# A change to a kernel

A Trainium2 kernel in raw Bass. Each change is traced through the code before it is run; then its result is given, and at the end why.

## The inputs

From the reference program:

~~~python
D_MODEL = 1024
BATCH = 1
SEQ = 256
DEPTH = 2
GRID_W = 64
CTX_LEN = 256
HEAD_DIM = 64
ATT_WIDTH = D_MODEL // 2
ML_WIDTH = D_MODEL // 4
POOL_WIDTH = D_MODEL - ATT_WIDTH - ML_WIDTH
MIX_WIDTH = ATT_WIDTH + ML_WIDTH + POOL_WIDTH
ATT_HEADS = ATT_WIDTH // HEAD_DIM
ATT_KV_HEADS = ATT_HEADS // 4
KV_WIDTH = ATT_KV_HEADS * HEAD_DIM
ML_HEADS = ML_WIDTH // HEAD_DIM
POOL_WINDOWS = (2, 4, 8, 16)
POOL_GROUPS = len(POOL_WINDOWS)
POOL_GROUP_DIM = POOL_WIDTH // POOL_GROUPS
N_GATES = 4 * ML_HEADS
IN_SPLITS = (ATT_WIDTH, KV_WIDTH, KV_WIDTH, ML_WIDTH, ML_WIDTH, ML_WIDTH, ML_WIDTH, N_GATES, POOL_WIDTH)
IN_WIDTH = sum(IN_SPLITS)
IN_OFFSETS = tuple(int(o) for o in np.cumsum(IN_SPLITS)[:-1])
D_FF = -(-8 * D_MODEL // (3 * 256)) * 256
Q_BLOCK = 128
CHUNK = 128
ROPE_THETA = 10000.0
EPS = 1e-6
F32 = jnp.float32
DEPTH_2 = 1
NORM_EPS = 1e-6
D_FF_2 = 2816
ATTN_HEAD_DIM = 64
ATTN_HEADS_PER_GROUP = 4
ATTN_GROUPS = ((128, 1), (512, 4), (2048, 16))
def setup_inputs(seed=0):
    out = dict(first_inputs(seed))
    for name, value in second_inputs(seed + 1).items():
        if name != "x":
            out[name + "_2"] = value
    return out
def setup_inputs(seed=0):
    import zlib
    import numpy as np
    out = dict(_drawn_inputs(seed))
    spreads = {}
    factors = {'q_norm': 8.0,
     'k_norm': 8.0,
     'ml_norm': 7.679,
     'gate_bias_2': 4.885,
     'rwkv_w2_2': 8.0,
     'rwkv_a0_2': 4.299,
     'rwkv_a2_2': 4.651,
     'rwkv_k_k_2': 5.367,
     'rwkv_k_a_2': 3.812,
     'rwkv_ln_w_2': 4.188,
     'rwkv_ln_b_2': 8.0,
     'ffn2_norm_2': 3.095}
    for name, (base, spread) in spreads.items():
        noise = np.random.default_rng([zlib.crc32(name.encode()), seed]).standard_normal(out[name].shape)
        drawn = base * np.exp(spread * noise) if base else spread * noise
        out[name] = jnp.asarray(drawn.astype(out[name].dtype))
    for name, factor in factors.items():
        out[name] = (out[name] * factor).astype(out[name].dtype)
    return out
~~~

## The kernel

This version passes the check below. Parts that the changes do not touch are left out, as marked.

~~~python
from contextlib import ExitStack
import numpy as np
import concourse.bass as bass
from concourse import mybir
F32 = mybir.dt.float32
F32R = mybir.dt.float32r
ALU = mybir.AluOpType
ACT = mybir.ActivationFunctionType
AX = mybir.AxisListType.X
P = 128
D = 1024
KT = D // P
T = 256
TA = 2 * T
# ... lines 15 to 28 left out
UNIT = 2048
# ... lines 30 to 32 left out
AQ, MQ, MO, MK, AK, FM_TILES = 0, 4, 6, 8, 10, 11
# ... lines 34 to 37 left out
def constant_table():
# ... lines 39 to 81 left out
    band = np.zeros((T, 4, T))
    for g, w in enumerate(POOL_WINDOWS):
        lo, hi = np.maximum(t - w // 2, 0), np.minimum(t + w // 2, T)
        s = t[:, None]
        band[:, g] = ((s >= lo) & (s < hi)) / (hi - lo).astype(f32)[None] - (s == t[None])
# ... lines 87 to 95 stand in the diff
    s, t = i[:, None] % CHUNK, np.arange(CHUNK)[None]
    c["gram"] = np.concatenate([s <= t, s < t, s <= t, s < t], 1) * 1.0
    c["eye64"] = (s == t) * 1.0
    lev, levT = [], []
    for l in range(LEVELS):
        b = 1 << l
        low = (s // (2 * b) == t // (2 * b)) & (s % (2 * b) >= b) & (t % (2 * b) < b)
        lev.append(low)
# ... lines 104 to 111 left out
    at, out = 0, {}
# ... lines 113 to 116 left out
CONSTS = constant_table()
COMMON = ("ident", "ones", "blockones", "fold")
BLOCK1 = ("rot1", "cos1", "sin1", "tri0", "tri1", "band", "sel")
BLOCK2 = tuple(k for k in CONSTS if k not in COMMON + BLOCK1)
CONST_AT, COMMON_N = column_map([(k, CONSTS[k].shape[1]) for k in COMMON])
# ... lines 122 to 141 left out
for _l in range(DEPTH):
# ... lines 143 to 153 left out
FM_ORDER = [(MK, True), (MQ, False), (AQ, False), (AQ + 2, False), (AK, True), (MO, False)]
FILL_FROM = 2
# ... lines 156 to 158 left out
    for i, (tile, full) in list(enumerate(FM_ORDER))[FILL_FROM:]:
# ... lines 160 to 180 left out
UNITS, FIRST_OF_KIND = [], {}
# ... lines 182 to 194 left out
for _i in range(ADA_FIRST):
    load_next("ada0", _i)
for _l in range(DEPTH):
    load_all(f"tma{_l}")
    for _i in range(FILL_FROM):
        load_next(f"fm{_l}", _i)
    for _n in range(-1, STEPS):
        for _x, (_p, _i) in enumerate(FILL_UNITS):
# ... lines 203 to 209 left out
        for _i in range(_f):
# ... lines 211 to 214 left out
        for _i in range(len(COLUMNS[f"down{_l}_{_x}"])):
# ... lines 216 to 220 left out
for _n, _, _ in PHASES[[n for n, _, _ in PHASES].index("up2_0"):]:
# ... lines 222 to 225 left out
GROUPS, FIRST_GROUP = [], {}
def groups(name, n, banks, act, dve, at=None):
    FIRST_GROUP[name] = len(GROUPS)
    for x in range(n):
        bank = (GROUPS[-1][0] + GROUPS[-1][1]) % 4 if GROUPS else 0
        bank += -bank % banks
        GROUPS.append((bank % 4 if at is None else at[x % len(at)], banks, act, dve))
def ffn_groups(r):
    n = TA if r == 0 else T
    for x, f in enumerate(FFN_PARTS[r]):
        groups(f"up{r}_{x}", f, 2 * n // 512, 1, 1)
        groups(f"down{r}_{x}", KT, 1, 0, 1)
FILL_BANKS = (5, 6)
for _l in range(DEPTH):
# ... lines 240 to 246 stand in the diff
ffn_groups(2)
for _i in range(6):
    groups(f"qk_{_i}", 1, 1, 1 - _i % 2, _i % 2)
FIRST_GROUP["qk"] = FIRST_GROUP["qk_0"]
groups("v", 2, 2, 1, 1)
groups("rkv", 14, 1, 1, 1, (0, 1))
groups("attn_up", 4, 1, 0, 1)
groups("rwkv_out", 4, 1, 0, 1)
groups("w_o", KT, 1, 0, 1)
ffn_groups(3)
ACT_EMPTIED = np.cumsum([g[2] for g in GROUPS]).tolist()
DVE_EMPTIED = np.cumsum([g[3] for g in GROUPS]).tolist()
BEFORE = [max([x for x in range(g) if GROUPS[x][0] < GROUPS[g][0] + GROUPS[g][1] and GROUPS[g][0] < GROUPS[x][0] + GROUPS[x][1]],
              default=None) for g in range(len(GROUPS))]
# ... lines 261 to 266 left out
for _u in SPLIT_UNITS:
    _n, _i = UNITS[_u][:2]
# ... lines 269 to 280 left out
    elif _n[:2] == "fm":
        _l = int(_n[2])
        _end = max(fill_group(_l, x) for x, p in enumerate(FILL[_l]) if p[:2] == ("fm", _i))
    elif _n[:3] == "tmb":
        _l = int(_n[3])
        _end = fill_group(_l, len(FILL[_l]) - 1) if _i else None
    elif _n == "attn_up":
        _end = FIRST_GROUP[_n] + 3
    else:
        _end = FIRST_GROUP[_n] + _i
# ... lines 291 to 293 left out
SLOT, HAD = [], []
_last = [None] * (W_SLOTS + 1)
for _s, _u in enumerate(SPLIT_UNITS):
# ... lines 297 to 302 stand in the diff
    HAD.append(_last[_slot])
    _last[_slot] = _s
NORMS = [(0, TA), (0, TA), (0, TA), (T, T)] + [(T, T)] * 5
# ... lines 306 to 309 left out
class Chain:
    def __init__(self, eng, sem):
        self.eng, self.sem, self.n = eng, sem, 0
    def __call__(self, ins):
        ins.then_inc(self.sem, 1)
        self.n += 1
        self.eng.wait_ge(self.sem, self.n)
def build(nc, dram, out):
    ctx = ExitStack()
    with ctx:
        def sb(name, *shape):
            return ctx.enter_context(nc.sbuf_tensor(name, [P, *shape], F32))
        def sem(name):
# ... lines 323 to 328 stand in the diff
        scl = [sb(f"scl{x}", 2, KT, 2) for x in range(DEPTH)]
        eps_col = sb("eps_col", 4)
        late_gain, late_root = sb("late_gain", KT), sb("late_root", KT)
        AREA = 37888
        W_N = W_SLOTS * 2 * UNIT
        FIXED = AREA - 3 * TA - TA - 2 * TA
        PROJ, TM_AT = W_N, W_N + FM_TILES * TA
        H_IN = TM_AT + 4 * TM
        FREE = H_IN + 2 * KT * TA
# ... lines 338 to 344 left out
        assert FREE + 8096 <= AREA - 2 * TA and HIDDEN + 2 * FT * T <= FIXED and FREE2 + 3072 + 1824 <= FIXED
        def over(name, at, shape, dtype=F32R):
            with ExitStack() as room:
                if at:
                    room.enter_context(nc.sbuf_tensor(f"below_{name}", [P, at], F32))
                return room.enter_context(nc.sbuf_tensor(name, [P, *shape], dtype))
# ... lines 351 to 356 stand in the diff
        hidden_both = over("hidden_both", HIDDEN, [max(FFN_PARTS[0]), 2, TA])
        hidden_lat = over("hidden_lat", HIDDEN, [FT, 2, T])
        h_mix = over("h_mix", H_MIX, [KT, 2, T])
        attn = over("attn", ATTN, [2, 2, T])
        y_out = over("y_out", H_MIX, [KT, 2, T])
        merged = over("merged", FREE2, [KT, 2, T])
        work = sb("work", AREA)
        ps = ctx.enter_context(nc.psum_tensor("ps", [P, 8, 512], F32))
        def K(name):
            at, n = CONST_AT[name]
            return const[:, at:at + n]
        def C(name, j=0, n=1, rows=slice(0, P)):
# ... lines 369 to 381 left out
        proj = work[:, PROJ:TM_AT].rearrange("p (m t) -> p m t", t=TA)
        tm = work[:, TM_AT:H_IN].rearrange("p (k c) -> p k c", c=TM)
        par_in, const_in, first_in, x_in, second_in, lora2_in = (sem(f"{x}_in") for x in ("par", "const", "first", "x", "second", "lora2"))
        loaded = [sem(f"loaded{j}") for j in range(RING)]
        raw_done, unit_done = sem("raw_done"), sem("unit_done")
        w_high, w_low = sem("w_high"), sem("w_low")
        group_done, act_emptied, dve_emptied = sem("group_done"), sem("act_emptied"), sem("dve_emptied")
        chains = {e: sem(f"{e}_chain") for e in ("act", "dve", "pool")}
        stored = sem("stored")
# ... lines 391 to 404 left out
        def raw_unit(eng, x):
            u = RAW_UNITS[x]
            eng.wait_ge(loaded[u % RING], 16 * (u // RING + 1))
            return ring[:, u % RING, :]
        split_upto = {"act": 0, "dve": 0}
        def act_split(act, upto):
            while split_upto["act"] < min(upto, len(SPLIT_UNITS)):
# ... lines 412 to 415 left out
                if HAD[s] is not None:
                    kind, count = RELEASE[HAD[s]]
                    act.wait_ge(group_done if kind == "group" else unit_done, count)
                act.activation(slots[SLOT[s]][:, 0, 0:cols], ring[:, u % RING, 0:cols], ACT.Copy).then_inc(w_high, 1)
                split_upto["act"] += 1
        def dve_split(dve, upto):
            while split_upto["dve"] < min(upto, len(SPLIT_UNITS)):
# ... lines 423 to 426 left out
                dve.tensor_tensor(slots[SLOT[s]][:, 1, 0:cols], ring[:, u % RING, 0:cols], slots[SLOT[s]][:, 0, 0:cols],
                                  ALU.subtract).then_inc(w_low, 1)
# ... lines 429 to 446 left out
        def pe_residual(pe, phase, h, c0, n, kt, norm=None, order=None):
            s0, g0 = FIRST_OF_KIND[phase], FIRST_GROUP[phase]
            order = order or list(range(kt))
            for m in range(KT):
                bank = pe_group(pe, g0 + m)
                for x, k in enumerate(order):
# ... lines 453 to 457 left out
                    if x == kt - 1:
                        mm.then_inc(group_done, 1)
# ... lines 460 to 463 left out
        def dve_residual(dve, phase, c0, n, gates, norm=None):
            s0, g0 = FIRST_OF_KIND[phase], FIRST_GROUP[phase]
            kt = FFN_PARTS[int(phase[4])][int(phase[6])] if phase[:4] == "down" else KT
            for m in range(KT):
                dve_split(dve, s0 + ((m + 1) * kt - 1) // TPU + 1 + AHEAD)
                bank = GROUPS[g0 + m][0]
                dve.wait_ge(group_done, g0 + m + 1)
# ... lines 471 to 483 left out
        def act_residual(act, phase, c0, n, norm=None):
            s0, g0 = FIRST_OF_KIND[phase], FIRST_GROUP[phase]
            kt = FFN_PARTS[int(phase[4])][int(phase[6])] if phase[:4] == "down" else KT
            for m in range(KT):
                act_split(act, s0 + ((m + 1) * kt - 1) // TPU + 1 + AHEAD)
                if norm is not None:
# ... lines 490 to 493 left out
                    if norm in LATE:
                        act.activation(h_lat[:, m, 0, :], xT[:, m, T:TA], ACT.Copy, scale=gain_of(norm, m)).then_inc(h_high, 1)
        norm_sq, norm_add, norm_sum, norm_rt, norm_x = (sem(f"norm_{x}") for x in ("sq", "add", "sum", "rt", "x"))
        h_high, h_low = sem("h_high"), sem("h_low")
        x_ready = sem("x_ready")
# ... lines 499 to 520 left out
        def pe_square_sums(pe, r):
# ... lines 522 to 525 left out
            pe.matmul(ps[:, 5, 0:n], K("ones"), square[:, square_at(KT - 1), 0:n], start=False, stop=True).then_inc(norm_sum, 1)
# ... lines 527 to 538 left out
        def dve_norm(dve, r, dst, scale, low=None, before=None):
# ... lines 540 to 545 left out
            for m in range(KT + 1):
# ... lines 547 to 550 left out
                if m >= 1 and low is not None:
                    h, shift = low
                    for x, (lo, hi) in enumerate(norm_pieces(r)):
                        dve.wait_ge(h_high, H_DONE[r] + (m - 1) * per + x + 1)
                        src, high, o = dst(m - 1, lo, hi), h[:, m - 1, 0, lo:hi], h[:, m - 1, 1, lo:hi]
# ... lines 556 to 575 left out
        def dve_late_low(dve, norm, m):
            dve.wait_ge(h_high, H_DONE[LATE[norm]] + m + 1)
            dve.scalar_tensor_tensor(out=h_lat[:, m, 1, :], in0=xT[:, m, T:TA], scalar=gain_of(norm, m), in1=h_lat[:, m, 0, :],
                                     op0=ALU.mult, op1=ALU.subtract).then_inc(h_low, 1)
        late_v, late_rt, up_scaled = sem("late_v"), sem("late_rt"), sem("up_scaled")
# ... lines 581 to 615 left out
        h_gated = sem("h_gated")
        def hidden_done(r, x, f):
            return sum(FT for y in range(r)) + sum(FFN_PARTS[r][:x]) + f
        def pe_ffn(pe, r, norm, next_norm):
            hidden, h, n, c0 = ffn_operands(r)
            for x, f in enumerate(FFN_PARTS[r]):
                up = f"up{r}_{x}"
                for i in range(f):
# ... lines 624 to 634 left out
                    mm.then_inc(group_done, 1)
# ... lines 636 to 650 left out
        def act_ffn(act, r, next_norm):
            _, _, n, c0 = ffn_operands(r)
            for x, f in enumerate(FFN_PARTS[r]):
                up = f"up{r}_{x}"
                for i in range(f):
                    g = FIRST_GROUP[up] + i
                    act_split(act, FIRST_OF_KIND[up] + i + 1 + AHEAD)
                    act.wait_ge(group_done, g + 1)
# ... lines 659 to 672 left out
        def dve_ffn(dve, r, gates, next_norm):
            hidden, _, n, c0 = ffn_operands(r)
            for x, f in enumerate(FFN_PARTS[r]):
                up = f"up{r}_{x}"
                for i in range(f):
# ... lines 678 to 680 left out
                    if x and i == 0:
                        dve.wait_ge(group_done, g + 1)
                    if r >= 2:
                        if i == 0:
                            dve_late_root(dve, {2: 4, 3: 7}[r])
                        dve.wait_ge(group_done, g + 1)
# ... lines 687 to 693 left out
                    dve.tensor_tensor(hidden[:, i, 1, :], t, hidden[:, i, 0, :], ALU.subtract).then_inc(h_gated, 1)
# ... lines 695 to 697 left out
        cond_ready, ada_rows, ada_cols = (sem(f"ada_{x}") for x in ("cond", "rows", "cols"))
# ... lines 699 to 706 left out
        def ada_row(x):
            return (stage_buf if x < ADA_UNITS else square)[:, x % 2, 0:ADA_COLS]
# ... lines 709 to 715 stand in the diff
            act.activation(ada_row(x), ps[:, bank, 0:ADA_COLS], ACT.Copy).then_inc(ada_rows, 1)
        def pe_ada(pe):
# ... lines 718 to 754 left out
        p_in = [sem(f"p_in{b}") for b in range(2)]
        p_acc, p_taken = sem("p_acc"), sem("p_taken")
# ... lines 757 to 802 left out
        def unit_tokens(layer, full):
            return (0, TA) if full or layer < DEPTH - 1 else (T, T)
        def fm_out(layer, i, m):
            _, n = unit_tokens(layer, FM_ORDER[i][1])
            bank = GROUPS[FIRST_GROUP[f"fm{layer}_{i}"]][0]
            return ps[:, bank + m, 0:n] if n == TA else ps[:, bank, m * n:(m + 1) * n]
        def pe_project(pe, layer):
# ... lines 810 to 822 left out
            mm.then_inc(group_done, 1)
            for i, (tile, full) in enumerate(FM_ORDER[:FILL_FROM]):
# ... lines 825 to 828 left out
                for m in range(2):
                    for k in range(KT):
                        mm = weight_tile(pe, fm_out(layer, i, m), s, (m * KT + k) * P, P, h_in[:, k, 0, c0:c0 + n],
# ... lines 832 to 834 left out
                mm.then_inc(group_done, 1)
            if layer == DEPTH - 1:
                pe.wait_ge(ml_abs, layer + 1)
                for x in range(EARLY):
                    pe_fill(pe, layer, x)
            pe_gate_columns(pe, layer)
# ... lines 841 to 846 stand in the diff
            eng.wait_ge(group_done, g + 1)
            bank = GROUPS[g][0] + 2 * me
            half = tm[:, 2 * me:2 * me + 2, :]
            copy(half[:, :, MG:AV], ps[:, bank:bank + 2, MG - 4:AV - 4])
            for tt in range(2):
                ins = copy(half[:, tt, MV:MG].rearrange("p (h c) -> p h c", h=4)[:, :, 0:HD],
                           ps[:, bank + tt, 0:4 * HD].rearrange("p (h c) -> p h c", h=4))
            ins.then_inc(mine, 1)
            split(eng, s0 + 2 + (me == 0))
            gate_rows(eng, layer)
# ... lines 857 to 870 stand in the diff
            return FIRST_OF_KIND[f"fm{layer}"] + FILL_FROM + sum(fill_split_step(layer, x) <= step for x in range(len(FILL_UNITS)))
        def pe_fill(pe, layer, x):
            phase, i, m, k0, k1, at, done = FILL[layer][x]
            s, g = FIRST_OF_KIND[f"{phase}{layer}"] + i, fill_group(layer, x)
            bank = GROUPS[g][0]
# ... lines 876 to 878 left out
            for k in range(k0, k1):
                if phase == "fm":
                    c0, n = unit_tokens(layer, FM_ORDER[i][1])
# ... lines 882 to 887 left out
            if done:
                mm.then_inc(group_done, 1)
# ... lines 890 to 893 left out
        def act_fill_pieces(act, layer, pieces):
            for x in pieces:
# ... lines 896 to 899 left out
                act.wait_ge(group_done, g + 1)
# ... lines 901 to 914 left out
        qk_ss, qk_rot, qk_r, qk_rt, qk_kb, qk_bc, qk_k = (sem(f"qk_{x}") for x in ("ss", "rot", "r", "rt", "kb", "bc", "k"))
# ... lines 916 to 938 left out
        def pe_qk_tile(pe, layer, step):
# ... lines 940 to 945 left out
            pe.matmul(ps[:, 4, 0:T], rot_gain[x // 4], proj[:, tile, T:TA], start=True, stop=True).then_inc(qk_rot, 1)
# ... lines 947 to 989 left out
        def dve_keys(dve, layer):
            dve.wait_ge(qk_bc, layer + 1)
            dve.wait_ge(qk_r, 5 * layer + 5)
            dve.tensor_tensor(proj[:, AK, :], proj[:, AK, :], ps[:, 4, :], ALU.mult).then_inc(qk_k, 1)
        at_s, at_max, at_exp, at_p, at_t, at_pt, at_o, at_high, at_out = (
            sem(f"at_{x}") for x in ("scores", "max", "exp", "probs", "turned", "probsT", "o", "high", "out"))
# ... lines 996 to 1001 left out
        def pe_attention(pe, layer):
# ... lines 1003 to 1006 left out
            for i in range(n + 2):
                if i == 1:
                    pe.wait_ge(pl_low, layer + 1)
                if i < n:
                    if i >= 2:
                        pe.wait_ge(at_exp, base + 2 * i - 2)
                    for x in (2 * i, 2 * i + 1):
                        qt, j, b, nk = units[x]
                        pe.matmul(ps[:, score_bank(x), 0:nk], proj[64 * b:64 * b + 64, AQ + j, qt * P:(qt + 1) * P],
                                  proj[64 * b:64 * b + 64, AK, 0:nk], start=True, stop=True).then_inc(at_s, 1)
# ... lines 1017 to 1042 left out
        def act_attention(act, layer):
            units, base = attention_units(layer), AT_BASE[layer]
            n = len(units)
            for i in range(n + 5):
# ... lines 1047 to 1057 left out
                if 2 <= i < n + 2:
# ... lines 1059 to 1063 left out
                    act.activation(probsT[x % 4][:, 0:nk], ps[:, 6 + x % 2, 0:nk], ACT.Copy).then_inc(at_pt, 1)
                if i >= 5 and units[i - 5][2] == 1:
# ... lines 1066 to 1068 left out
                    act.activation(mix[:, j, 0, qt * P:(qt + 1) * P], ps[:, (x // 2) % 2, 0:P], ACT.Copy).then_inc(at_high, 1)
        def dve_attention(dve, layer):
            units, base = attention_units(layer), AT_BASE[layer]
            n = len(units)
            for i in range(n + 6):
# ... lines 1074 to 1091 left out
                if i >= 6 and units[i - 6][2] == 1:
# ... lines 1093 to 1095 left out
                    dve.tensor_tensor(mix[:, j, 1, qt * P:(qt + 1) * P], ps[:, (x // 2) % 2, 0:P],
                                      mix[:, j, 0, qt * P:(qt + 1) * P], ALU.subtract).then_inc(at_out, 1)
        pl_mean, pl_in, pl_y, pl_high, pl_low = (sem(f"pl_{x}") for x in ("mean", "in", "y", "high", "low"))
# ... lines 1099 to 1132 left out
        def dve_pool_mix(dve, layer):
            c0, n = unit_tokens(layer, False)
            dve.wait_ge(pl_high, layer + 1)
            for g in range(2):
                ins = dve.scalar_tensor_tensor(out=mix[:, 6 + g, 1, c0:c0 + n], in0=ps[:, 5 + g, 0:n],
                                               scalar=C(f"pool_scale{layer}", g), in1=mix[:, 6 + g, 0, c0:c0 + n],
                                               op0=ALU.mult, op1=ALU.subtract)
            ins.then_inc(pl_low, 1)
        ml_t, ml_abs, ml_ln, ml_rows, ml_cols, ml_enm = (
            sem(f"ml_{x}") for x in ("gates_t", "abs", "ln", "rows", "cols", "enm"))
        ml_nb, ml_nbs, ml_s, ml_z, ml_e, ml_ez, ml_p, ml_num, ml_h = (
            sem(f"ml_{x}") for x in ("nb", "nb_sb", "s", "z", "e", "masked", "p", "num", "h"))
        ml_sq, ml_hn, ml_hT = (sem(f"ml_{x}") for x in ("sq", "hn", "hT"))
        ml_cols_taken = sem("ml_cols_taken")
        ma = Area(2 * 2 * UNIT, W_N)
        pbuf = ma(8 * TA).rearrange("p (s d t) -> p s d t", s=4, d=2)
        hsum = pbuf[:, 0].rearrange("p d (t h v) -> p (d t) h v", h=4, v=64)
        vones = tm[:, :, MV:MG].rearrange("p t (h c) -> p t h c", h=4)
        ma = Area(FREE, AREA - 2 * TA)
# ... lines 1152 to 1158 stand in the diff
        qk_sq, qk_scale = ma(TA), ma(40).rearrange("p (m t b) -> p m t b", t=4, b=2)
        rot_gain = [ma(P) for _ in range(2)]
        gated, pooled = nb[:, 0], nb[:, 1]
        probs = [ebuf[:, b, d] for b in range(2) for d in range(2)]
        probsT = [hnum[:, d].rearrange("p t h v -> p (t h v)")[:, b * TA:(b + 1) * TA] for d in range(2) for b in range(2)]
        at_small = proj[:, MK + 1, 0:4 * 64].rearrange("p (k n) -> p k n", k=4)
        key_rows = proj[:, MQ].rearrange("p (r d) -> p r d", d=HD)
# ... lines 1166 to 1178 left out
        def pe_gate_rows(pe, layer):
            pe.wait_ge(act_emptied, ACT_EMPTIED[FIRST_GROUP[f"tma{layer}"]])
            pe.wait_ge(dve_emptied, DVE_EMPTIED[FIRST_GROUP[f"tma{layer}"]])
# ... lines 1182 to 1185 left out
        def pe_gate_columns(pe, layer):
            pe.wait_ge(ml_rows, layer + 1)
            for k, row in enumerate((ml_pre[:, 0:4:2, :], ml_b)):
                for d in range(2):
                    for tt in range(4):
                        mm = pe.transpose(ps[:, 4, 4 * ((k * 2 + d) * 4 + tt):4 * ((k * 2 + d) * 4 + tt) + 4],
                                          row[:, d, tt * P:(tt + 1) * P], K("ident")[0:4, 0:4])
            mm.then_inc(ml_cols, 1)
        def pe_mlstm(pe, layer):
            c0, _ = unit_tokens(layer, False)
            def running_max(h, d):
                n = 2 * (4 * layer + h) + d
                if h >= 2:
                    pe.wait_ge(qk_r, 5 * layer + 2 * (h - 1))
                if h or d:
# ... lines 1201 to 1207 stand in the diff
                pe.wait_ge(ml_p, 4 * hh + 4)
                if h >= 1:
                    pe.wait_ge(ml_h, hh)
# ... lines 1211 to 1219 left out
            pe.wait_ge(first_in, 16)
# ... lines 1221 to 1224 left out
            for h in range(4):
                hh = 4 * layer + h
                b = 64 * (h % 2)
                for s in range(4):
# ... lines 1229 to 1236 stand in the diff
                    if layer == 0 and step:
                        pe_ada_fold(pe, ADA_FIRST + step - 1)
# ... lines 1239 to 1253 left out
        def pe_readout(pe, layer):
            pe.wait_ge(ml_hn, layer + 1)
            for tt in ml_tiles(layer):
                for f in range(2):
                    mm = pe.transpose(ps[:, f, tt * P:(tt + 1) * P],
# ... lines 1259 to 1264 stand in the diff
        def act_mlstm(act, layer):
            c0, n = unit_tokens(layer, False)
# ... lines 1267 to 1271 left out
            def take_running_max(h, d):
# ... lines 1273 to 1276 left out
                act.activation(nb[:, h % 2, d, :], ps[:, 4, 0:TA], ACT.Copy).then_inc(ml_nbs, 1)
# ... lines 1278 to 1281 left out
            for h in range(4):
                for s in range(4):
                    for d in range(2):
                        lo, hi = ml_range(s, d, c0)
# ... lines 1286 to 1291 stand in the diff
                    if s in (1, 2) and h < 3:
                        take_running_max(h + 1, s - 1)
                    if step >= 1:
                        act_fill(act, layer, step - 1)
                    act_split(act, fill_upto(layer, step))
            act.wait_ge(act_emptied, ACT_EMPTIED[max(fill_group(layer, x) for x, p in enumerate(FILL[layer])
                                                     if p[0] == "fm" and FM_ORDER[p[1]][0] == MO)])
            act.activation(proj[:, MO:MO + 2, c0:TA], proj[:, MO:MO + 2, c0:TA], ACT.Sigmoid).then_inc(ml_sig, 1)
# ... lines 1300 to 1312 left out
        def act_readout_high(act, layer):
            c0, _ = unit_tokens(layer, False)
            act.wait_ge(ml_mixed, layer + 1)
            act.activation(mix[:, 4:6, 0, c0:TA], gated[:, :, c0:TA], ACT.Copy).then_inc(ml_high, 1)
        ml_hsum, ml_sig, ml_ss, ml_rt, ml_mixed, ml_high = (sem(f"ml_{x}") for x in ("hsum", "sig", "ss", "rt", "mixed", "high"))
        def pool_mlstm(pool, layer):
            c0, _ = unit_tokens(layer, False)
            for h in range(4):
                for s in range(4):
                    for d in range(2):
# ... lines 1323 to 1325 left out
                        if lo <= s * P < hi:
                            diag = ebuf[:, s % 2, d, s * P:(s + 1) * P]
                            pool.tensor_tensor(diag, diag, K(f"tri{d}"), ALU.mult).then_inc(ml_ez, 1)
# ... lines 1329 to 1334 stand in the diff
            link(ins)
            lf, li = ml_pre[:, 1:4:2, :], ml_pre[:, 0:4:2, :]
            dve.scalar_tensor_tensor(out=ml_e1, in0=lf, scalar=-1.0, in1=lf, op0=ALU.mult, op1=ALU.max).then_inc(ml_abs, 1)
            dve_split(dve, FIRST_OF_KIND[f"fm{layer}"] + FILL_FROM + 1)
            dve.wait_ge(ml_ln, layer + 1)
            link(dve.scalar_tensor_tensor(out=lf, in0=lf, scalar=0.0, in1=ml_e1, op0=ALU.min, op1=ALU.subtract))
            z = ml_zero
            B, Dr, M = ml_b, li, ml_max
            def scans(dst, a, b, op):
                dve.tensor_tensor_scan(dst[:, 0, :], a[:, 0, :], b[:, 0, :], 0.0, op, op)
                link(dve.tensor_tensor_scan(dst[:, 1, 0:T][:, ::-1], a[:, 1, 0:T][:, ::-1], b[:, 1, 0:T][:, ::-1], 0.0, op, op))
                link(dve.tensor_tensor_scan(dst[:, 1, T:TA][:, ::-1], a[:, 1, T:TA][:, ::-1], b[:, 1, T:TA][:, ::-1],
                                            dst[:, 1, 0:1], op, op))
# ... lines 1348 to 1355 stand in the diff
            dve.tensor_copy(cols[:, 0].rearrange("p d t h -> p (d t h)"), ps[:, 4, 0:32]).then_inc(ml_cols_taken, 1)
            dve.wait_ge(ml_cols_taken, layer + 1)
            t0 = ml_tiles(layer)[0]
            dve.wait_ge(first_in, 16)
# ... lines 1360 to 1381 left out
            copy = lambda o, i: dve.tensor_copy(o, i)
# ... lines 1383 to 1385 left out
            for n in range(16):
# ... lines 1387 to 1390 left out
                dve.wait_ge(ml_s, m + 1)
                if s == 0 and h >= 1:
                    dve.wait_ge(ml_num, hh)
                for d in range(2):
                    lo, hi = ml_range(s, d, c0)
                    dve.wait_ge(ml_e, 2 * m + d + 1)
                    if lo <= s * P < hi:
                        ez += 1
                        dve.wait_ge(ml_ez, ez)
# ... lines 1400 to 1405 stand in the diff
                dve.wait_ge(ml_p, m + 1)
                if s == 1 and h >= 1:
                    outputs(h - 1)
# ... lines 1409 to 1463 left out
        def two_tiles(pe, phase, i, h, norm=None, late=None):
# ... lines 1465 to 1476 left out
            mm.then_inc(group_done, 1)
        sr_rot, sr_cos, sr_out = (sem(f"sr_{x}") for x in ("rot", "cos", "out"))
        two = lambda v: v.rearrange("p (m t) -> p m t", t=T)
        def pe_qkv(pe):
# ... lines 1481 to 1486 left out
            for c in range(2):
# ... lines 1488 to 1500 left out
                mm.then_inc(group_done, 1)
                if c == 0:
                    pe_rope(pe, 5)
        def qk_emptied(eng, i):
            g = FIRST_GROUP["qk"] + i
            if GROUPS[g][2]:
                eng.wait_ge(act_emptied, ACT_EMPTIED[g])
            else:
                eng.wait_ge(dve_emptied, DVE_EMPTIED[g])
# ... lines 1510 to 1515 left out
        def pool_rope(pool):
            for i in range(6):
# ... lines 1518 to 1520 left out
                pool.tensor_tensor(two(s_cos[i % 2]), qkT[:, 2 * i:2 * i + 2, :],
                                   K("cos2").unsqueeze(1).broadcast_to([P, 2, T]), ALU.mult).then_inc(sr_cos, 1)
# ... lines 1523 to 1528 left out
        def evacuate_qkv(eng, copy, mine, split, me, rope=None):
            for i in range(6):
                g = FIRST_GROUP["qk"] + i
                split(eng, FIRST_OF_KIND["qk"] + i + 1 + AHEAD)
                if GROUPS[g][2 + me]:
                    eng.wait_ge(group_done, g + 1)
                    copy(qkT[:, 2 * i:2 * i + 2, :], ps[:, GROUPS[g][0], :].rearrange("p (m t) -> p m t", t=T)).then_inc(mine, 1)
                if rope and i == 2:
                    eng.wait_ge(second_in, 16)
                if rope and i >= 2:
                    rope(eng, i - 2)
            for c in range(2):
# ... lines 1541 to 1544 left out
                eng.wait_ge(group_done, g + 1)
                copy(vtm[:, me, c * 384:(c + 1) * 384], ps[:, GROUPS[g][0] + me, 0:384]).then_inc(mine, 1)
# ... lines 1547 to 1562 left out
        def act_rkv(act, i):
            g = FIRST_GROUP["rkv"] + i
            n = min(2, R_TILES - RKV_ORDER[i])
            act.wait_ge(group_done, g + 1)
# ... lines 1567 to 1575 left out
        lora_ready = sem("lora_ready")
        S_UNITS = [(qt, hh) for qt in range(2) for hh in range(4)]
        s_max = sem("s_max")
# ... lines 1579 to 1638 left out
        def dve_dilated(dve, step):
            if step < len(S_UNITS):
# ... lines 1641 to 1644 left out
                dve.tensor_tensor(s_masked[:, 0:w], s_scores(w), K(f"see{S_UNITS[step][0]}"), ALU.add).then_inc(s_max, 1)
# ... lines 1646 to 1655 left out
        def dve_dilated_out(dve):
            dve.wait_ge(at_o, SB + len(S_UNITS))
            high, low = (attn[:, :, x, :].rearrange("p m (q t) -> p q m t", q=2) for x in range(2))
            o = ps[:, 3, :].rearrange("p (q m t) -> p q m t", q=2, m=2)
            link(dve.tensor_copy(high, o))
            dve.tensor_tensor(low, o, high, ALU.subtract).then_inc(attn_done, 1)
        attn_done = sem("attn_done")
# ... lines 1663 to 1723 left out
        (rw_kk, rw_ss, rw_mx, rw_rt, rw_lora, rw_sig, rw_ka, rw_log, rw_exp, rw_rk, rw_bon, rw_ops, rw_bonus) = (
            sem(f"rw_{x}") for x in ("kk", "ss", "mx", "rt", "lora", "sig", "ka", "log", "exp", "rk", "bon", "ops", "bonus"))
        (rw_tr, rw_taken, rw_gram, rw_gm, rw_aab, rw_T0, rw_X, rw_P, rw_Pc, rw_U, rw_T, rw_f, rw_fc, rw_z, rw_zc) = (
            sem(f"rw_{x}") for x in ("turned", "taken", "gram", "masked", "aab", "t_0", "x", "p", "p_sb", "tp", "t", "f",
                                     "f_sb", "z", "z_sb"))
        (rs_u, rs_U, rs_s, rs_st, rs_y, gn_y, gn_c, gn_sq, gn_ss, gn_rt, gn_n, gn_gate, gn_t, gn_out, gn_high, gn_done) = (
            sem(f"rs_{x}") for x in ("u", "u_sb", "s", "state", "y", "y_sb", "centred", "sq", "ss", "rt", "normed", "gate",
                                     "turned", "out", "high", "done"))
        gate_taken = sem("gate_taken")
# ... lines 1733 to 1765 left out
        def pe_lengths(pe, g):
# ... lines 1767 to 1770 left out
            pe.matmul(ps[:, 2, :], K("blockones"), flat(e_rn), start=True, stop=True).then_inc(rw_ss, 1)
        def pe_lora(pe, g, x):
# ... lines 1773 to 1776 left out
            rows = slice(64 * x, 64 * x + 64)
# ... lines 1778 to 1781 left out
        def pe_bonus(pe, g):
            pe.wait_ge(rw_rk, g + 1)
            pe.wait_ge(rw_sig, 2 * g + 2)
            pe.matmul(ps[:, 2, :], K("blockones"), flat(e_rn), start=True, stop=True).then_inc(rw_bon, 1)
        def pe_turn(pe, g):
# ... lines 1787 to 1797 left out
            for tt in range(2):
                if tt:
                    pe.wait_ge(rw_taken, 4 * g + 3)
                for q in range(4 * tt, 4 * tt + 4):
# ... lines 1802 to 1804 left out
                    for p in range(2):
                        c = 2 * tt + p
                        rows = slice(64 * p, 64 * p + 64)
# ... lines 1808 to 1823 left out
        def pe_level_p(pe, g, l):
# ... lines 1825 to 1827 left out
            for half in range(2):
# ... lines 1829 to 1831 left out
                for q in range(4 * half, 4 * half + 4):
                    for p in range(2):
                        rows = slice(64 * p, 64 * p + 64)
# ... lines 1835 to 1837 left out
        def pe_level_u(pe, g, l):
            if l == 0:
                pe.wait_ge(rw_taken, 4 * g + 4)
            for half in range(2):
                n = (g * (LEVELS - 1) + l) * 2 + half
                pe.wait_ge(rw_Pc, n + 1)
                for q in range(4 * half, 4 * half + 4):
                    o = (q % 4) * 128
                    for p in range(2):
                        rows = slice(64 * p, 64 * p + 64)
# ... lines 1848 to 1853 left out
        def pe_values(pe, g):
            if g:
                pe.wait_ge(gn_out, g)
            for q in range(8):
                for p in range(2):
                    rows = slice(64 * p, 64 * p + 64)
# ... lines 1860 to 1862 left out
        def pe_solved(pe, g):
            pe.wait_ge(rw_T, (g + 1) * (LEVELS - 1) * 2)
            for q in range(8):
                tt, j, hb = unit_of(q)
                for p in range(2):
                    rows = slice(64 * p, 64 * p + 64)
# ... lines 1869 to 1872 left out
            for q in range(8):
                for p in range(2):
                    rows = slice(64 * p, 64 * p + 64)
# ... lines 1876 to 1878 left out
        def pe_scan_step(pe, g, c):
            tt, p = c // 2, c % 2
            rows = slice(64 * p, 64 * p + 64)
# ... lines 1882 to 1993 left out
        def act_turned(act, g):
            for x, (bank, dst) in enumerate(((4, g_at), (5, g_bh), (2, g_v), (7, g_kh))):
                act.wait_ge(rw_tr, 4 * g + x + 1)
                act.activation(dst, ps[:, bank, :].rearrange("p (q d) -> p q d", d=HD), ACT.Copy).then_inc(rw_taken, 1)
        def act_level(act, g, l):
            for half in range(2):
                n = (g * (LEVELS - 1) + l) * 2 + half
                act.wait_ge(rw_P, n + 1)
                act.activation(g_P[:, 4 * half:4 * half + 4, :], by_unit(ps[:, 4 + half, 0:256], 4), ACT.Copy).then_inc(rw_Pc, 1)
        def act_values(act, g):
            act.wait_ge(rw_f, g + 1)
            act.activation(g_F, by_unit(ps[:, 0, :], 8), ACT.Copy).then_inc(rw_fc, 1)
# ... lines 2006 to 2017 left out
        def act_output(act, g):
            act.wait_ge(gn_out, g + 1)
            act.activation(y_out[:, 2 * g:2 * g + 2, 0, :], y_now, ACT.Copy).then_inc(gn_high, 1)
# ... lines 2021 to 2074 left out
        def dve_logs(dve, g):
# ... lines 2076 to 2078 left out
            dve.tensor_tensor(chunks(e_le), chunks(e_ls)[:, :, CHUNK - 1:CHUNK].broadcast_to([P, 8, CHUNK]), chunks(e_ls),
                              ALU.subtract).then_inc(rw_log, 1)
# ... lines 2081 to 2145 left out
        def dve_scan_values(dve, g, c):
            tt, p = c // 2, c % 2
            rows = slice(64 * p, 64 * p + 64)
# ... lines 2149 to 2181 left out
        def dve_output_low(dve, g):
            high, low = (y_out[:, 2 * g:2 * g + 2, x, :] for x in range(2))
# ... lines 2184 to 2455 left out
    return np.concatenate([tiles(x, w.shape[1]) for x in (w[:D // 2], w[D // 2:])], 0)
def layout(i):
# ... lines 2458 to 2460 left out
    for l in range(DEPTH):
# ... lines 2462 to 2466 left out
        fm = tiles(np.concatenate([mk, mq, aq, ak, np.zeros_like(ak), mo], 1), P)
# ... lines 2468 to 2491 left out
    def put(name, v, rows=slice(0, P)):
        at, n = PAR_AT[name]
# ... lines 2494 to 2532 left out
~~~

## The check

Each version is built for the chip and then run in the instruction-level simulator with its race detector on. The run must end, and the outputs must be finite and agree with the reference within bounds. A version can fail by a data race, a semaphore race, a deadlock, NaN or inf, wrong values, a read of memory that it has not written, or a refusal by the build. The simulator fills memory that was never written with NaN and refuses most reads of bytes that still belong to an earlier tile.

## Change 1, to the kernel above

~~~diff
--- before.py
+++ after.py
@@ -87,9 +87,9 @@
     c["band"] = band.reshape(2, P, 4, T).transpose(1, 0, 2, 3).reshape(P, -1)
     sel = np.zeros((P, 4, P))
     for h in range(4):
-        sel[h, h] = 1
+        sel[h, h] = sel[32 + h, h] = 1
     c["sel"] = sel.reshape(P, -1)
-    fold = np.zeros((P, 2))
+    fold = np.zeros((P, 8))
     for j in range(4):
         fold[32 * j, 0] = fold[32 * j + 1, 1] = 1
     c["fold"] = fold
@@ -240,7 +240,7 @@
     groups(f"tma{_l}", 1, 4, 1, 1)
     for _i, (_tile, _full) in enumerate(FM_ORDER[:FILL_FROM]):
         _banks = 2 * (TA if _full else tokens_of(_l)) // 512
-        groups(f"fm{_l}_{_i}", 1, _banks, int(_banks == 2), 1)
+        groups(f"fm{_l}_{_i}", 1, _banks, 1, 1)
     groups(f"fill{_l}", sum(p[-1] for p in FILL[_l]), 1, 1, 0, FILL_BANKS)
     groups(f"out{_l}", KT, 1, 0, 1)
     ffn_groups(_l)
@@ -297,6 +297,8 @@
     _n, _i = UNITS[_u][:2]
     _free = 2 if (_n[:2] == "fm" and _i >= FILL_FROM) or _n[:3] == "tmb" else W_SLOTS
     _slot = min(range(_free), key=lambda j: -1 if _last[j] is None else _last[j])
+    if _n[:3] == "tma" or (_n[:2] == "fm" and _i < FILL_FROM):
+        _slot = {"tma": (0, 1), "fm": (2, 0)}[_n[:-1]][_i]
     if _n in ("attn_up", "rwkv_out"):
         _slot = W_SLOTS if _n == "attn_up" else _i % W_SLOTS
     SLOT.append(_slot)
@@ -323,6 +325,9 @@
             return ctx.enter_context(nc.semaphore(name))
         xT = sb("xT", KT, TA)
         ring = sb("ring", RING, UNIT)
+        with ExitStack() as room:
+            room.enter_context(nc.sbuf_tensor("below_sel", [P, CONST_AT["sel"][0]], F32))
+            sel = room.enter_context(nc.sbuf_tensor("sel", [P, 4, P], F32R))
         const = sb("const", CONST_N)
         par = sb("par", PAR_N)
         mod = [sb(f"mod{x}", 48, 2) for x in range(DEPTH)]
@@ -351,6 +356,9 @@
         REST = FREE2 + 3 * D
         slots = [over(f"W{x}", x * 2 * UNIT if x < W_SLOTS else REST, [2, UNIT]) for x in range(W_SLOTS + 1)]
         h_in = over("h_in", H_IN, [KT, 2, TA])
+        proj_part = over("proj_part", PROJ, [FM_TILES, TA])
+        ml_part = over("ml_part", 2 * 2 * UNIT + 4 * TA, [2, 2, TA])
+        ml_neg = over("ml_neg", FREE + 12 * TA, [2, TA])
         mix = over("mix", H_IN, [KT, 2, TA])
         h_both = over("h_both", H_FFN, [KT, 2, TA])
         h_lat = over("h_lat", H_FFN, [KT, 2, T])
@@ -709,7 +717,7 @@
         def ada_fold(pe, x, i):
             for m in range(2):
                 at = ADA_FOLD + 4 * i + 2 * m
-                mm = pe.matmul(ps[:, 7, at:at + 2], ada_row(x)[:, m * P:(m + 1) * P], K("fold"), start=True, stop=True)
+                mm = pe.matmul(ps[:, 7, at:at + 2], ada_row(x)[:, m * P:(m + 1) * P], K("fold")[:, 0:2], start=True, stop=True)
             return mm
         def take_ada(act, x, bank):
             act.wait_ge(raw_done, x + 1)
@@ -841,6 +849,22 @@
             last = FIRST_GROUP[f"fill{layer}"] - 1
             pe.wait_ge(act_emptied, ACT_EMPTIED[last])
             pe.wait_ge(dve_emptied, DVE_EMPTIED[last])
+        mq_high, mq_low = sem("mq_high"), sem("mq_low")
+        by_segment = lambda v: v.rearrange("p (s t) -> p s t", t=T)
+        def beside(tile, c0, n):
+            return ml_part[:, int(tile == MK), c0 // T:(c0 + n) // T, 0:T]
+        def act_second_heads(act, layer):
+            act.wait_ge(ml_s, 16 * layer + 8)
+            for tile, full in FM_ORDER[:FILL_FROM]:
+                c0, n = unit_tokens(layer, full)
+                act.activation(beside(tile, c0, n), by_segment(proj[:, tile + 1, c0:c0 + n]), ACT.Copy).then_inc(mq_high, 1)
+        def dve_second_heads(dve, layer):
+            for i, (tile, full) in enumerate(FM_ORDER[:FILL_FROM]):
+                c0, n = unit_tokens(layer, full)
+                dve.wait_ge(mq_high, 4 * layer + 2 + i + 1)
+                ins = dve.tensor_tensor(by_segment(proj_part[:, tile + 1, c0:c0 + n]), by_segment(proj[:, tile + 1, c0:c0 + n]),
+                                        beside(tile, c0, n), ALU.subtract)
+            ins.then_inc(mq_low, 1)
         def evacuate_project(eng, copy, mine, split, layer, me, gate_rows):
             s0, g = FIRST_OF_KIND[f"fm{layer}"], FIRST_GROUP[f"tma{layer}"]
             split(eng, s0 + 1)
@@ -857,14 +881,14 @@
             for i, (tile, full) in enumerate(FM_ORDER[:FILL_FROM]):
                 c0, n = unit_tokens(layer, full)
                 g = FIRST_GROUP[f"fm{layer}_{i}"]
-                if GROUPS[g][1] == 2:
+                high = proj_part[:, tile, c0:c0 + n]
+                if me == 0:
                     eng.wait_ge(group_done, g + 1)
-                    copy(proj[:, tile + me, c0:c0 + n], fm_out(layer, i, me)).then_inc(mine, 1)
-                elif GROUPS[g][2 + me]:
-                    eng.wait_ge(group_done, g + 1)
-                    for m in range(2):
-                        ins = copy(proj[:, tile + m, c0:c0 + n], fm_out(layer, i, m))
-                    ins.then_inc(mine, 1)
+                    eng.activation(high, fm_out(layer, i, 0), ACT.Copy).then_inc(mq_high, 1)
+                    copy(proj[:, tile + 1, c0:c0 + n], fm_out(layer, i, 1)).then_inc(mine, 1)
+                else:
+                    eng.wait_ge(mq_high, 4 * layer + i + 1)
+                    eng.tensor_tensor(beside(tile, c0, n), by_segment(fm_out(layer, i, 0)), by_segment(high), ALU.subtract).then_inc(mine, 1)
             if me == 0:
                 split(eng, s0 + 4)
         def fill_upto(layer, step):
@@ -1152,7 +1176,7 @@
         nb = ma(2 * 2 * TA).rearrange("p (b d t) -> p b d t", b=2, d=2)
         ebuf = ma(4 * TA).rearrange("p (b d t) -> p b d t", b=2, d=2)
         hnum = ma(4 * TA).rearrange("p (d t h v) -> p d t h v", d=2, h=4, v=64)
-        ml_neg = ma(2 * TA)[0:4].rearrange("p (d t) -> p d t", d=2)
+        ml_neg_rows = ma(2 * TA)[0:32]
         cols = ma(64).rearrange("p (k d t h) -> p k d t h", k=2, d=2, t=4)
         hden = ma(3 * 2 * 4).rearrange("p (k d t) -> p k d t", k=3, d=2)
         hss = ma(2 * 16).rearrange("p (k n) -> p k n", k=2)
@@ -1201,7 +1225,7 @@
                     pe.wait_ge(ml_nbs, n)
                 else:
                     pe.wait_ge(ml_cols_taken, layer + 1)
-                pe.matmul(ps[:, 4, 0:TA], K("sel")[0:4, h * P:(h + 1) * P], ml_neg[:, d, :], start=True, stop=True)\
+                pe.matmul(ps[:, 4, 0:TA], sel[0:36, h, :], ml_neg[0:36, d, :], start=True, stop=True)\
                     .then_inc(ml_nb, 1)
             def sums(h):
                 hh = 4 * layer + h
@@ -1229,8 +1253,15 @@
                     n = 4 * hh + s
                     if n >= 2 + 16 * layer:
                         pe.wait_ge(ml_p, n - 1)
-                    pe.matmul(ps[:, n % 2, c0:TA], proj[b:b + 64, MK + h // 2, s * P:(s + 1) * P],
-                              proj[b:b + 64, MQ + h // 2, c0:TA], start=True, stop=True).then_inc(ml_s, 1)
+                    if (h, s) == (2, 0):
+                        pe.wait_ge(mq_low, layer + 1)
+                    o, rows = by_segment(ps[:, n % 2, c0:TA]), slice(b, b + 64)
+                    k = [proj_part[rows, MK + h // 2, s * P:(s + 1) * P], beside(MK, s // 2 * T, T)[rows, 0, s % 2 * P:(s % 2 + 1) * P]]
+                    q = [by_segment(proj_part[rows, MQ + h // 2, c0:TA]), beside(MQ, c0, TA - c0)[rows]]
+                    high, low = (0, 1) if h < 2 else (1, 0)
+                    pe.matmul(o, k[high], q[high], start=True, stop=False)
+                    pe.matmul(o, k[high], q[low], start=False, stop=False)
+                    pe.matmul(o, k[low], q[high], start=False, stop=True).then_inc(ml_s, 1)
                     if s in (1, 2) and h < 3:
                         running_max(h + 1, s - 1)
                     step = 4 * h + s
@@ -1259,6 +1290,9 @@
                                       hsum[:, tt, 2 * f:2 * f + 2, :].rearrange("p h v -> p (h v)"), K("ident"))
             mm.then_inc(ml_hT, 1)
         def act_gate_rows(act, layer):
+            if layer == 0:
+                act.wait_ge(first_in, 16)
+                act.activation(sel[0:36], K("sel")[0:36].rearrange("p (h c) -> p h c", h=4), ACT.Copy)
             act.wait_ge(ml_abs, layer + 1)
             alink(act.activation(ml_e1, ml_e1, ACT.Exp, scale=-1.0))
             act.activation(ml_e1, ml_e1, ACT.Ln, bias=1.0).then_inc(ml_ln, 1)
@@ -1286,6 +1320,8 @@
                         m = 8 * (4 * layer + h) + 2 * s + d
                         act.wait_ge(ml_z, m + 1)
                         act.activation(ebuf[:, s % 2, d, lo:hi], ebuf[:, s % 2, d, lo:hi], ACT.Exp).then_inc(ml_e, 1)
+                    if (h, s) == (2, 0):
+                        act_second_heads(act, layer)
                     step = 4 * h + s
                     if layer == 0 and step >= 1:
                         take_ada(act, ADA_FIRST + step - 1, 7)
@@ -1329,6 +1365,7 @@
         def dve_gate_rows(dve, layer):
             dve.memset(vones[:, :, :, 64:65], 1.0)
             dve.memset(ml_zero, 0.0)
+            dve.memset(ml_neg_rows, 0.0)
             dve.wait_ge(ml_t, layer + 1)
             for ty in range(4):
                 ins = dve.tensor_scalar(ml_pre[:, ty, :], ps[0:4, 4 + ty, :], C(f"b_gates{layer}", ty, 1, slice(0, 4)), None, ALU.add)
@@ -1348,8 +1385,10 @@
             scans(B, lf, z.unsqueeze(1).broadcast_to([4, 2, TA]), ALU.add)
             link(dve.tensor_tensor(Dr, li, B, ALU.subtract))
             scans(M, Dr, Dr, ALU.max)
-            dve.tensor_scalar(ml_neg, M, -1.0, None, ALU.mult)
+            dve.tensor_scalar(ml_neg[0:4], M, -1.0, None, ALU.mult)
             dve.tensor_tensor(B, B, M, ALU.add).then_inc(ml_rows, 1)
+            dve.wait_ge(ml_rows, layer + 1)
+            dve.scalar_tensor_tensor(out=ml_neg[32:36], in0=M, scalar=-1.0, in1=ml_neg[0:4], op0=ALU.mult, op1=ALU.subtract)
         def dve_mlstm(dve, layer):
             c0, _ = unit_tokens(layer, False)
             dve.wait_ge(ml_enm, layer + 1)
@@ -1400,6 +1439,8 @@
                     ins = dve.scalar_tensor_tensor(out=pbuf[:, s, d, lo:hi], in0=ps[:, m % 2, lo:hi], scalar=0.125,
                                                    in1=ebuf[:, s % 2, d, lo:hi], op0=ALU.mult, op1=ALU.mult)
                 ins.then_inc(ml_p, 1)
+                if n == 7:
+                    dve_second_heads(dve, layer)
                 if n in QK_STEPS:
                     dve_qk_tile(dve, layer, n)
                 dve_split(dve, fill_upto(layer, n))
~~~

### Trace

1. The diff, in order.
 - `sel` gains rows 32..35. `fold` widens from 2 to 8 columns.
 - The first two fm groups always count one act and one dve emptying.
 - tma and early fm units get fixed slots: (0,1) and (2,0).
 - New F32R views: `sel` inside const, `proj_part` over proj, `ml_part` at 4·UNIT+4·TA, `ml_neg` at FREE+12·TA.
 - `ada_fold` reads `K("fold")[:, 0:2]`.
 - New semaphores mq_high and mq_low, with `beside`, `act_second_heads` and `dve_second_heads`.
 - `evacuate_project` has ACT write the high part, DVE the low part, and ACT copy the second tile.
 - `running_max` contracts over 36 rows.
 - Scores become three matmuls in banks 0/1.
 - ACT rounds sel in layer 0. DVE memsets 32 rows of ml_neg and writes its low part to rows 32..35.

2. Do the views land on their bytes? nb, ebuf and hnum take 4·TA each from FREE, so the old ml_neg began at FREE+12·TA, which is where the new view starts. `sel` sits at `CONST_AT["sel"][0]`, and const is allocated next from the same base. The wider fold adds 24 bytes per partition and keeps that offset a multiple of 8 columns if the other widths are. `[:, 0:2]` keeps the fold matmul's shape.

3. Are all 36 contracted rows written? `dve.memset(ml_neg_rows, 0.0)` covers rows 0..31, `ml_neg[0:4]` replaces 0..3, and the last instruction fills 32..35. Its two inputs both start in quadrant 0, and `dve.wait_ge(ml_rows, layer + 1)` orders its read of `ml_neg[0:4]`. PE's first running max waits on ml_cols_taken, which a later instruction of the FIFO DVE queue increments. sel rows 0..35 come from ACT after first_in; the chain ml_ln, ml_rows, ml_cols, ml_cols_taken reaches PE. These reads are covered.

4. Does ml_part overwrite pbuf? With three slots (the fixed slot indices and pbuf agree), W_N is 12288. pbuf is 8192..12288, 1024 columns per s. ml_part is 10240..12288, namely pbuf s=2 and s=3. `beside` uses only columns 0:T of each half. Sources s=2,3 are tokens 256..511; the forward direction reaches later tokens, and the backward scan handles 0:T before T:TA, so their products belong in T:TA. The left-out ml_range has the exact bounds, but the scans support disjoint halves.

5. Is slot 2 still in use when beside is written? fm_0 occupies slot 2. DVE's first beside write waits mq_high, incremented after ACT waited fm_0's group_done, so PE has finished those weights. Later fills use slots 0 and 1 only.

6. Forced slots in layer 1: fills from s=4 alternate 1,0,1,0,1,0. The output and FFN units (4+34) then rotate 2,1,0, ending in slot 1, with the preceding unit in slot 2. So tma1_1 in slot 1 waits for the last down unit, a distance of two rather than three. Could DVE stall in the split while PE needs a bank? Four banks let PE run up to four groups. For a last part of 6 tiles, the last unit spans groups 5..7, three. Larger parts span fewer. AHEAD and the norm waits are left out; no cycle is shown.

7. Semaphore counts. mq_high rises by 4 per layer: two in evacuation, two in `act_second_heads`. DVE waits 1, 2, 3, 4 in layer 0 and 5..8 in layer 1. ACT's `ml_s >= 16*layer + 8` means all of heads 0 and 1 have been scored before beside is overwritten. PE waits mq_low before (2,0).

8. Deadlock at the head switch? DVE after n=7 waits mq_high 3. ACT increments it at step 8 after waiting ml_z for step 8. If DVE produced that z only at n=8, it would hang. The lines producing z are left out; the two-deep ebuf admits production one step ahead. ml_s 8 itself precedes the gated PE scores. This stays unproved either way.

9. Scores algebra: heads 0,1 have high in proj_part and low beside; heads 2,3 are reversed through `(1, 0)`. The terms are high·high, high·low, low·high with start once and stop once. Shapes are [64, segments, 256] against the same segmentation of the bank. Values hold.

10. PSUM reads in evacuation. Layer 0: MK and MQ both have n=512, so `fm_out` gives `bank + m`. ACT's second-tile copy reads bank+1 while DVE reads bank. Those are disjoint.

11. Layer 1, MQ: `unit_tokens(1, False)` is (256,256), so n=256 and the group has 2·256/512 = 1 bank. `fm_out` returns `ps[:, bank, m * n:(m + 1) * n]`: columns 0..255 for m=0 and 256..511 for m=1 of the same bank. Formerly `int(_banks == 2)` gave this group to DVE alone.

12. Now ACT issues `eng.activation(high, fm_out(layer, i, 0), ...)` with mq_high reaching 6, then at once `copy(proj[:, tile + 1, ...], fm_out(layer, i, 1))`. DVE waits mq_high ≥ 6 and reads `fm_out(layer, i, 0)`. What orders ACT's second read against DVE's read? mq_high comes before the copy; the copy increments act_emptied, on which DVE does not wait here. Nothing orders them. DVE's previous item, MK's low part, was released a whole group earlier, so overlap is likely.

13. Is read against read harmless? The Trainium skill's PSUM page says a ScalarE read and a VectorE read of one bank and quadrant collide even at disjoint columns, with an error raised and wrong reader data. All 128 partitions are read by both, so every quadrant is shared.

14. Ranking: the layer-1 MQ bank is touched by two engines with no order, shown fully by printed lines. The z-ahead question and the layer-1 slot distance rest on hidden lines. The forecast is a PSUM bank conflict at layer 1's MQ evacuation, with the doubt that the check may not count two reads as one.

Verdict before the run: it fails with a data race (chance of passing: 45 in 100).

### Result

The version read memory that it had not written, or went out of bounds.

~~~text
RuntimeError: Attempt to read data for sbuf tensor ml_neg (id: 33) accessed memory that's potentially conflicting with
  - work (line 323, 
~~~

## Trying a fix

The message says a read through `ml_neg` (id 33) met bytes still held by `work`; line 323 is the `nc.sbuf_tensor` call inside `sb`, which allocates `work`, and the text is cut there. The running maximum reads `ml_neg[0:36, d, :]`. Rows 0..3 and 32..35 are written through `ml_neg`, but rows 4..31 only by `dve.memset(ml_neg_rows, 0.0)`, which the change added and whose target is a slice of `work`. Step 3 counted those rows as covered: their values are, their owner is not. A repair has to write rows 4..31 through `ml_neg` before PE reads them. Copying the zeros there keeps the memset in F32 and uses a form already printed, a copy into F32R. The printed reads of `sel`, `proj_part` and `ml_part` follow writes through those same names.

~~~diff
--- before.py
+++ after.py
@@ -1366,5 +1366,6 @@
             dve.memset(vones[:, :, :, 64:65], 1.0)
             dve.memset(ml_zero, 0.0)
-            dve.memset(ml_neg_rows, 0.0)
+            link(dve.memset(ml_neg_rows, 0.0))
+            dve.tensor_copy(ml_neg[0:32], ml_neg_rows.rearrange("p (d t) -> p d t", d=2))
             dve.wait_ge(ml_t, layer + 1)
             for ty in range(4):
~~~

All 36 rows now reach PE through `ml_neg`. `link` orders the copy after the memset, later linked instructions precede the write of `ml_neg[0:4]`, and `ml_cols_taken` still orders the PE read. The link adds one to a count that its chain keeps itself. What remains is what the stop hid: the two readers of the one PSUM bank in layer 1, the head switch and the forced slots. The patch itself is safe; these weigh against a pass. Chance of passing: 77 in 100.

The patched version failed with a data race.

~~~text
PsumBankConflict: PSUM bank conflict (core 0): DVE READ(ps) and the earlier Activation READ(ps) both use PSUM bank 2, partitions 0-31, and nothing orders them: the earlier instruction is Activation instruction #354 and engine DVE is only synchronized with Activation instructions through #353. Two engines may not access one 2048-byte PSUM bank within the same 32-partition quadrant at the same time, reads included and whether or not their bytes overlap (here partitions 0-127 on Activation and 0-127 on DVE): the bank is one single-ported RAM per partition and the hardware does not arbitrate. On trn2 the NEFF runs to completion and NRT reports TRAINIUM_NC_ERROR_TYPE_PSUM_COLLISION (NRT_EXEC_COMPLETED_WITH_ERR, code 1004), a colliding read can return corrupted data and a colliding Activation or DVE write is mostly dropped; measured for every pairing of a PE write, an Activation read or write and a DVE read or write in one block, clean across quadrants and across banks. Order the two with a semaphore wait, or put them on different banks. (neuron-cc's scheduler fences such pairs, in a pass 
~~~

### A second try, on top of the first

The first fault is gone: `ml_neg` is no longer named. Another that its stop had hidden now shows, the one of steps 11 to 13. In layer 1, `tma1` takes banks 0..3, MK banks 0 and 1, and MQ, with n=256, bank 2 alone. ACT reads columns 0..255 of it for `high`, raising `mq_high`, and then 256..511 in its copy. DVE waits only on `mq_high` and reads columns 0..255. So Activation #353 is likely the former, and #354 the unordered copy. Setting `int(_banks == 2)` to 1 and replacing the `elif` branch brought ACT into this group. DVE's read has to follow the copy, whose `mine` is likely `act_emptied`; a wait for `ACT_EMPTIED[g]` does that without moving the bank's release. MK and layer 0 use separate banks. The text is cut at "in a pass".

~~~diff
--- before.py
+++ after.py
@@ -889,4 +889,5 @@
                 else:
                     eng.wait_ge(mq_high, 4 * layer + i + 1)
+                    eng.wait_ge(act_emptied, ACT_EMPTIED[g])
                     eng.tensor_tensor(beside(tile, c0, n), by_segment(fm_out(layer, i, 0)), by_segment(high), ALU.subtract).then_inc(mine, 1)
             if me == 0:
~~~

`ACT_EMPTIED[g]` counts ACT's emptyings up to and including this group, so the wait passes only after the second-tile copy, and the two reads of bank 2 are ordered. ACT's copy waits on nothing beyond the `group_done` that its `high` already needed, so the wait adds no cycle. It does rest on ACT emptying its groups in order, as PE's waits on the same table do. Layer 1's forced slots and the numerical bounds remain the open risks. Chance of passing: 84 in 100.

The patched version passed the check.

The pass and the second message confirm both faults, though the patched version was not run on a chip. The first patch changes only which name last wrote rows 4..31, so it only quiets the check; the second cures the bank conflict, with `mine` read as `act_emptied` by a guess at left-out lines. It adds more order than needed: only layer 1's MQ group shares a bank, yet in the other three groups DVE's subtraction now also waits for ACT's second-tile copy.

## Why change 1 failed

Two rules decide the case. The check's own statement refuses most reads of bytes that still belong to another tensor. Before the change, `running_max` contracted `ml_neg[:, d, :]`, four rows of a slice of `work` written under that name, so no second owner existed.

The second rule is the one that step 13 takes from the Trainium skill's PSUM page: two engines may not use one bank and quadrant at once, reads included. Before, `int(_banks == 2)` left the one-bank group to DVE alone.

By the code, a chip would read the same zeros in the padding rows, ordered by the later `ml_cols_taken` on DVE's queue, so the first failure concerns only the checker. The bank conflict is a hazard of the chip itself.

The trace in hindsight. Step 3 went wrong. It counted `dve.memset(ml_neg_rows, 0.0)` as the writer of rows 4..31 and ended "These reads are covered." It checked addresses and order, but assumed that a write through `work` counts for a read through `ml_neg`. Step 2 had already placed both names on the same bytes, and the stated check, that most reads of bytes of an earlier tile are refused, showed the fault.

Step 14 consequently ranked a layer-1 event first, although layer 0's first running max comes earlier.

Steps 11 to 13 hold: once the first fault was gone, the run stopped at the bank conflict they describe. The doubt in step 14, that the check may not count two reads as one, was unfounded.

The head switch of step 8 and the forced slots of step 6 caused no failure in the run that passed.

To carry over. When a change lays a second tensor over existing bytes, check for all bytes read through either name which tensor name last wrote them, padding rows cleared by a memset included; matching addresses and order do not satisfy this checker. When a change brings a second engine to a PSUM bank, order the two engines' accesses, reads included and even at disjoint columns, or keep them in different banks or quadrants.
